# A change to a kernel

A Trainium2 kernel in Tile. Each change is traced through the code before it is run; then its result is given, and at the end why.

## The inputs

From the reference program:

~~~python
D_MODEL = 2048
BATCH = 1
SEQ = 512
DEPTH = 1
CHUNK = 64
N_META = 16
HEAD_DIM = 128
D_ATTN = D_MODEL // 2
ATTN_HEADS = D_ATTN // HEAD_DIM
POOL_WINDOWS = (2, 4, 8, 16)
N_POOL_GROUPS = len(POOL_WINDOWS)
D_POOL = D_MODEL // 2
POOL_GROUP_DIM = D_POOL // N_POOL_GROUPS
D_FF = 11 * D_MODEL // 4
CONV_WIDTH = 3
Q_BLOCK = 128
EPS = 1e-6
SPLIT_SIZES = (D_ATTN, D_ATTN, D_ATTN, ATTN_HEADS, D_POOL, D_MODEL, D_MODEL)
SPLIT_IDX = tuple(int(i) for i in np.cumsum(SPLIT_SIZES)[:-1])
D_IN = sum(SPLIT_SIZES)
F_OFF = 3 * D_ATTN
kernel_name = 'hybrid_fox_pool_convffn'
_drawn_inputs = setup_inputs
def setup_inputs(seed: int = 0) -> dict:
    key = jax.random.key(seed)
    ks = jax.random.split(key, 18)
    f32 = jnp.float32
    nrm = lambda k, shape, s: jax.random.normal(k, shape, f32) * s
    gain = lambda k, n: jnp.ones((DEPTH, n), f32) + nrm(k, (DEPTH, n), 0.02)
    b_in = nrm(ks[4], (DEPTH, D_IN), 0.02)
    f_bias = jax.random.uniform(ks[5], (DEPTH, ATTN_HEADS), f32, 1.0, 5.0)
    b_in = b_in.at[:, F_OFF:F_OFF + ATTN_HEADS].add(f_bias)
    return {
        'x': nrm(ks[0], (BATCH, SEQ, D_MODEL), 1.0),
        'meta_tokens': nrm(ks[1], (N_META, D_MODEL), 1.0),
        'mix_pre_g': gain(ks[2], D_MODEL),
        'w_in': nrm(ks[3], (DEPTH, D_MODEL, D_IN), D_MODEL ** -0.5),
        'b_in': b_in,
        'w_attn_o': nrm(ks[6], (DEPTH, D_ATTN, D_MODEL), D_ATTN ** -0.5),
        'pool_w': nrm(ks[7], (DEPTH, N_POOL_GROUPS, POOL_GROUP_DIM, POOL_GROUP_DIM), POOL_GROUP_DIM ** -0.5),
        'pool_scale': jnp.ones((DEPTH, D_POOL), f32) + nrm(ks[8], (DEPTH, D_POOL), 0.1),
        'w_pool_o': nrm(ks[9], (DEPTH, D_POOL, D_MODEL), D_POOL ** -0.5),
        'w_out': nrm(ks[10], (DEPTH, D_MODEL, D_MODEL), D_MODEL ** -0.5),
        'mix_post_g': gain(ks[11], D_MODEL),
        'ffn_pre_g': gain(ks[12], D_MODEL),
        'w_ffn_up': nrm(ks[13], (DEPTH, D_MODEL, 2 * D_FF), D_MODEL ** -0.5),
        'ffn_conv_w': nrm(ks[14], (DEPTH, CONV_WIDTH, 2 * D_FF), CONV_WIDTH ** -0.5),
        'ffn_conv_b': nrm(ks[15], (DEPTH, 2 * D_FF), 0.02),
        'w_ffn_down': nrm(ks[16], (DEPTH, D_FF, D_MODEL), D_FF ** -0.5),
        'ffn_post_g': gain(ks[17], D_MODEL),
    }
def setup_inputs(seed=0):
    import zlib
    import numpy as np
    out = dict(_drawn_inputs(seed))
    spreads = {}
    factors = {'mix_pre_g': 2.981,
     'mix_post_g': 3.519,
     'ffn_pre_g': 3.493,
     'ffn_conv_b': 3.475,
     'ffn_post_g': 4.884}
    for name, (base, spread) in spreads.items():
        noise = np.random.default_rng([zlib.crc32(name.encode()), seed]).standard_normal(out[name].shape)
        drawn = base * np.exp(spread * noise) if base else spread * noise
        out[name] = __import__('jax').numpy.asarray(drawn.astype(out[name].dtype))
    for name, factor in factors.items():
        out[name] = (out[name] * factor).astype(out[name].dtype)
    return out
~~~

## The kernel

This version passes the check below.

~~~python
from contextlib import ExitStack
import concourse.bass as bass
import concourse.tile as tile
from concourse import mybir
from concourse._compat import with_exitstack
F32 = mybir.dt.float32
F32R = mybir.dt.float32r
AF = mybir.ActivationFunctionType
OP = mybir.AluOpType
AX = mybir.AxisListType
PSUM = bass.MemoryType.PSUM
DRAM = bass.MemoryType.DRAM
RAW, HI, LO = 5, 4, 4
P = 128
D = 2048
KT = D // P
META = 16
SEQ = 512
L = META + SEQ
T0 = META - 2
NT = L - T0
NA = 258
NB = 256
HB = T0 + NA
H = 8
DFF = 5632
FT = DFF // P
GRP = 4
NG = FT // GRP
EPS = 1e-6
NEG = -1e30
SCALE = P ** -0.5
C_BIN = 0
C_G = [64, 80, 96, 112]
C_W = 128
C_B = C_W + 3 * 88
C_PS = C_B + 88
C_BF = C_PS + 8
C_N = C_BF + 1
def f32(ap):
    return ap.bitcast(F32)
@with_exitstack
def block(ctx, tc, xT, win, wf, wao, wpw, wpo, wout, wup, wdn, consts, out):
    nc = tc.nc
    ctx.enter_context(tc.manual_schedule())
    act, dve, pool, pe = nc.scalar, nc.vector, nc.gpsimd, nc.tensor
    cp = ctx.enter_context(tc.tile_pool(name="const", bufs=1))
    fp = ctx.enter_context(tc.tile_pool(name="act", bufs=70))
    wp = ctx.enter_context(tc.tile_pool(name="wts", bufs=2))
    sp = ctx.enter_context(tc.tile_pool(name="small", bufs=4))
    pp = ctx.enter_context(tc.tile_pool(name="psum", bufs=2, space=PSUM))
    dp = ctx.enter_context(tc.tile_pool(name="dram", bufs=1, space=DRAM))
    def F(name, dt=F32, n=L):
        return fp.tile([P, n], dt, name=name, tag="F")
    def mm_ps(name):
        return pp.tile([P, 1024], F32, name=name, tag="mm", bufs=3)
    def s_ps(name):
        return pp.tile([P, 512], F32, name=name, tag="s", bufs=2)
    cs = cp.tile([P, C_N], F32, name="cs")
    def col(i, n=1):
        return cs[:, i:i + n]
    order = []
    for h in range(H):
        order += [("in", h), ("in", 8 + h), ("in", 16 + h)]
    LAG = 4
    for i in range(16 + LAG):
        if i < 16:
            order.append(("in", 32 + i))
        if i >= LAG and (i - LAG) % 2 == 0:
            order.append(("ao", (i - LAG) // 2))
    order += [("in", 24 + j) for j in range(8)]
    LAG2 = 2
    for i in range(16 + LAG2):
        if i < 16:
            order.append(("in", 48 + i))
        if i == 0:
            order.append(("pw",))
        if i >= LAG2 and (i - LAG2) % 2 == 0:
            order.append(("po", (i - LAG2) // 2))
    order += [("out", i) for i in range(16)] * 2
    NH = 5
    ups = lambda f0, f1: [("up", s * FT + f) for f in range(f0, f1) for s in (0, 1)]
    order += ups(0, NH) * 2
    for g in range(NG):
        if g + 1 < NG:
            order += ups(max(NH, (g + 1) * GRP), (g + 2) * GRP)
        order += [("dn", g, m) for m in range(4)]
    srcs = {
        "in": lambda m: win[m], "ao": lambda c: wao[c], "pw": lambda: wpw, "po": lambda c: wpo[c],
        "out": lambda m: wout[m], "up": lambda m: wup[m], "dn": lambda g, m: wdn[g, m],
    }
    raws, ready = [], []
    at = {"load": 0, "conv": 0, "use": 0}
    NL = 2 * len(order)
    def load_next():
        n = at["load"]
        if n < NL:
            key = order[n // 2]
            raw = wp.tile([P, 1024], F32, name="wraw", tag="wraw", bufs=RAW)
            c = 1024 * (n % 2)
            nc.sync.dma_start(raw, srcs[key[0]](*key[1:])[:, c:c + 1024])
            raws.append(raw)
            at["load"] += 1
    def convert_next(copy=act.copy):
        n = at["conv"]
        if n < NL - 8:
            if n == at["load"]:
                load_next()
            raw = raws[n]
            raws[n] = None
            hi = wp.tile([P, 1024], F32R, name="whi", tag="whi", bufs=HI)
            lo = wp.tile([P, 1024], F32R, name="wlo", tag="wlo", bufs=LO)
            copy(hi, raw)
            dve.tensor_tensor(lo, raw, f32(hi), op=OP.subtract)
            ready.append((hi, lo))
            at["conv"] += 1
    def weights(*key, ahead=1):
        n = at["use"]
        assert order[n] == key, (order[n], key)
        at["use"] += 1
        while at["conv"] < min(NL - 8, 2 * n + 2 + (2 if ahead else -1)):
            convert_next()
        while at["load"] < min(NL, 2 * n + 2 + 2 * ahead + RAW):
            load_next()
        def w(t):
            if t >= 8 and ahead:
                while at["conv"] < min(NL - 8, 2 * n + 5):
                    convert_next()
            c = P * (t % 8)
            hi, lo = ready[2 * n + t // 8]
            return hi[:, c:c + P], lo[:, c:c + P]
        return w
    def last_weights(i):
        at["quarter"] = at.get("quarter", 2 * NL - 2 * 4 * 2)
        while at["quarter"] < min(2 * NL, 2 * NL - 16 + i + 5):
            q = at["quarter"]
            raw = raws[q // 2][:, 512 * (q % 2):512 * (q % 2 + 1)]
            hi, lo = F("dh", F32R, 512), F("dl", F32R, 512)
            split(raw, hi, lo)
            last_w.append((hi, lo))
            at["quarter"] += 1
            while at["load"] < min(NL, q // 2 + 1 + RAW):
                load_next()
        return last_w[i]
    last_w = []
    class Side:
        def __init__(self):
            self.gens, self.wait = [], 0.0
        def add(self, gen):
            self.gens.append(gen)
        def tick(self, us):
            if self.gens:
                self.wait -= us
            while self.gens and self.wait <= 0:
                try:
                    self.wait += next(self.gens[0])
                except StopIteration:
                    self.gens.pop(0)
        def finish(self):
            while self.gens:
                self.wait = 0.0
                self.tick(0.0)
    side = Side()
    def split(src, hi, lo):
        act.copy(hi, src)
        dve.tensor_tensor(lo, src, f32(hi), op=OP.subtract)
    def mm3(parts, nk, w, x):
        us = sum(3 * (xs.stop - xs.start) / 2330.0 for _, xs in parts)
        for k in range(nk):
            wh, wl = w(k)
            xh, xl = x(k)
            for j, (a, b) in enumerate(((wh, xh), (wh, xl), (wl, xh))):
                for po, xs in parts:
                    pe.matmul(po, a, b[:, xs], start=k == 0 and j == 0, stop=k == nk - 1 and j == 2)
            side.tick(us)
    ones = cp.tile([P, P], F32, name="ones")
    pool.memset(ones, 1.0)
    ident = cp.tile([P, P], F32, name="ident")
    pool.affine_select(ident, ones, [[1, P]], OP.is_equal, 0.0, base=0, channel_multiplier=-1)
    def rstd_from(accs, dst, n, ps=None):
        if ps is None:
            ps, c0 = s_ps("ps_rs"), 0
            parts = [(slice(0, n), slice(0, n))]
        else:
            c0, parts = 248, FULL
        for po, c in parts:
            for j, t in enumerate(accs):
                pe.matmul(ps[:, po], ones, t[:, c], start=j == 0, stop=j == len(accs) - 1)
        a, s = F("rs_a", n=n), F("rs_s", n=n)
        dve.tensor_scalar(a, ps[:, c0:c0 + n], 1.0 / D, EPS, op0=OP.mult, op1=OP.add)
        act.activation(s, a, AF.Sqrt)
        dve.reciprocal(dst, s)
        dve.tensor_tensor(s, a, dst, op=OP.mult)
        dve.scalar_tensor_tensor(s, s, -0.5, dst, op0=OP.mult, op1=OP.mult)
        dve.scalar_tensor_tensor(dst, s, 1.5, dst, op0=OP.add, op1=OP.mult)
    FULL = [(slice(248, 512), slice(0, 264)), (slice(512, 776), slice(264, 528))]
    TAIL = [(slice(254, 512), slice(T0, HB)), (slice(512, 768), slice(HB, L))]
    wfr = cp.tile([P, KT * H + KT], F32, name="wfr")
    xr = [F("xr") for _ in range(KT)]
    nc.sync.dma_start(wfr, wf)
    for k in range(KT):
        nc.sync.dma_start(xr[k], xT[k])
        if k in (1, 7, 13, 15):
            load_next()
        if k == 2:
            nc.sync.dma_start(cs, consts)
    warm = sp.tile([P, 1], F32, name="warm", bufs=1)
    dve.memset(warm, 0.0)
    act.activation(warm, warm, AF.Identity)
    wf_s2 = [wp.tile([P, 8, P], F32R, name="wf_s", tag="wlo", bufs=LO) for _ in range(2)]
    wfr3 = wfr[:, :KT * H].rearrange("p (k m) -> p k m", m=H)
    dve.memset(f32(wf_s2[0]), 0.0)
    pool.memset(f32(wf_s2[1]), 0.0)
    def split_f(t):
        src = wfr3[:, 8 * t:8 * t + 8]
        act.copy(wf_s2[t][:, :, 0:H], src)
        dve.tensor_tensor(wf_s2[t][:, :, 32:32 + H], src, f32(wf_s2[t][:, :, 0:H]), op=OP.subtract)
    xh = [F("xh", F32R) for _ in range(KT)]
    xl = [F("xl", F32R) for _ in range(KT)]
    xacc = [F("acc"), F("acc")]
    sq = {}
    def square_sum(k):
        if k >= 2:
            (pool if k % 2 else dve).tensor_tensor(xacc[k % 2], xacc[k % 2], sq.pop(k), op=OP.add)
    pf, pq = [s_ps("pf"), s_ps("pf")], mm_ps("pq")
    w_f = lambda k: wf_s2[k // 8][:, k % 8]
    w_q = None
    for k in range(KT):
        g = wfr[:, KT * H + k:KT * H + k + 1]
        if k == 0:
            split_f(0)
        act.activation(xh[k], xr[k], AF.Identity, scale=g)
        dve.scalar_tensor_tensor(xl[k], xr[k], g, f32(xh[k]), op0=OP.mult, op1=OP.subtract)
        if k == 1:
            w_q = weights("in", 0, ahead=0)
            split_f(1)
        if k < 2:
            act.activation(xacc[k], xr[k], AF.Square)
        else:
            sq[k] = F("sq")
            if k % 2:
                pool.tensor_tensor(sq[k], xr[k], xr[k], op=OP.mult)
            else:
                act.activation(sq[k], xr[k], AF.Square)
        if k >= 3:
            square_sum(k - 3)
        for j, b in enumerate((xh, xl)):
            for po, xs in zip(pf, (slice(0, 264), slice(264, L))):
                pe.matmul(po[:, :264], w_f(k), b[k][:, xs], start=k == 0 and j == 0, stop=k == KT - 1 and j == 1)
        for kk in ((), (0, 1))[k == 1] if k < 2 else (k,):
            for j, (a, b) in enumerate(((0, xh), (0, xl), (1, xh))):
                for po, xs in TAIL:
                    pe.matmul(pq[:, po], w_q(kk)[a], b[kk][:, xs], start=kk == 0 and j == 0,
                              stop=kk == KT - 1 and j == 2)
        if k == 7:
            convert_next()
    for k in range(KT - 3, KT):
        square_sum(k)
    pq = pq[:, 254:768]
    rstd = cp.tile([P, L], F32, name="rstd")
    c_dram = dp.tile([H, L], F32, name="c_dram")
    ccol = cp.tile([P, 4, H], F32, name="ccol")
    ccol2 = cp.tile([2, H], F32, name="ccol2")
    cmeta = cp.tile([2, H, META], F32, name="cmeta")
    def norm_x():
        yield 7.0
        rstd_from(xacc, rstd, L, mm_ps("ps_rs"))
    def forget():
        fx, fa, fb, fc = (F(n)[:H] for n in ("fx", "fa", "fb", "fc"))
        for e in range(2):
            c = slice(264 * e, 264 * e + 264)
            act.copy(fa[:, c], pf[e][32:32 + H, :264])
            dve.tensor_tensor(fx[:, c], fa[:, c], pf[e][:H, :264], op=OP.add)
        dve.tensor_tensor(fx, fx, rstd[:H], op=OP.mult)
        act.activation(fx, fx, AF.Identity, bias=cs[:H, C_BF:C_BF + 1])
        act.activation(fa, fx, AF.Abs)
        yield 2.0
        act.activation(fa, fa, AF.Exp, scale=-1.0)
        dve.tensor_scalar(fb, fa, 1.0, None, op0=OP.add)
        act.activation(fc, fb, AF.Ln)
        yield 2.0
        dve.tensor_scalar(fb, fb, -1.0, None, op0=OP.add)
        dve.tensor_tensor(fa, fa, fb, op=OP.subtract)
        dve.tensor_tensor(fc, fc, fa, op=OP.add)
        dve.scalar_tensor_tensor(fx, fx, 0.0, fc, op0=OP.min, op1=OP.subtract)
        yield 2.0
        cur, nxt = fx, fa
        sh = 1
        while sh < L:
            dve.tensor_copy(nxt[:, :sh], cur[:, :sh])
            dve.tensor_tensor(nxt[:, sh:], cur[:, sh:], cur[:, :L - sh], op=OP.add)
            cur, nxt = nxt, (fb if nxt is fa else fa)
            sh *= 2
            yield 2.0
        nc.gpsimd.dma_start(c_dram, cur)
        nc.gpsimd.dma_start(cmeta, c_dram[:, :META].unsqueeze(0).to_broadcast([2, H, META]))
        yield 12.0
        pc = s_ps("pc")
        for i in range(4):
            pe.transpose(pc[:, 8 * i:8 * i + 8], cur[:, META + P * i:META + P * (i + 1)], ident[:H, :H])
        dve.tensor_copy(ccol, pc[:, :32].rearrange("p (i h) -> p i h", h=H))
        pc2 = s_ps("pc2")
        pe.transpose(pc2[:2, :H], cur[:, T0:META], ident[:H, :H])
        dve.tensor_copy(ccol2, pc2[:2, :H])
    def proj(name, w, full):
        ps = mm_ps(name)
        parts = FULL if full else TAIL
        mm3([(ps[:, po], xs) for po, xs in parts], KT, w, lambda k: (xh[k], xl[k]))
        return ps[:, 248:776] if full else ps[:, 254:768]
    vmeta = cp.tile([P, H, META], F32, name="vmeta")
    ah, al = [None] * H, [None] * H
    s2 = cp.tile([2, H, META], F32, name="s2")
    def qkv(h):
        r = {}
        def evac(nm, base, full, ps):
            cols = slice(0, L) if full else slice(T0, L)
            b = col(C_BIN + base + h)
            t = F("t_" + nm)
            dve.tensor_tensor(t[:, cols], ps, rstd[:, cols], op=OP.mult)
            if nm == "v":
                act.activation(t, t, AF.Identity, bias=b)
                r["v"] = t
                dve.tensor_copy(vmeta[:, h, :], t[:, :META])
            else:
                hi, lo = F(nm + "h", F32R), F(nm + "l", F32R)
                act.activation(hi[:, cols], t[:, cols], AF.Identity, bias=b)
                dve.scalar_tensor_tensor(lo[:, cols], t[:, cols], b, f32(hi[:, cols]), op0=OP.add, op1=OP.subtract)
                r[nm] = (hi, lo)
        todo = []
        for nm, base, full in (("q", 0, False), ("k", 8, True), ("v", 16, True)):
            if h == 0 and nm == "q":
                todo.append((nm, base, full, pq))
                continue
            todo.append((nm, base, full, proj("p" + nm, weights("in", base + h), full)))
            if h == 0 and nm == "k":
                side.finish()
                side.add(forget())
            for e in todo:
                evac(*e)
            todo = []
        return r
    def crow_load(h):
        crow = F("crow")
        nc.gpsimd.dma_start(crow, c_dram[h:h + 1, :].to_broadcast([P, L]))
        return crow
    def normalise(s, st, nk):
        dve.reciprocal(st[:, 3:4], st[:, 2:3])
        dve.tensor_scalar(s[:, :nk], s[:, :nk], st[:, 3:4], None, op0=OP.mult)
    def attention(h, r):
        crow = crow_load(h)
        yield 3.0
        qh, ql = r["q"]
        kh, kl = r["k"]
        vT = r["v"]
        vh, vl = F("vh", F32R, SEQ), F("vl", F32R, SEQ)
        vmh = sp.tile([META, P], F32R, name="vmh", bufs=2)
        vml = sp.tile([META, P], F32R, name="vml", bufs=2)
        pv = s_ps("pv")
        for j in range(4):
            pe.transpose(pv[:, P * j:P * (j + 1)], vT[:, META + P * j:META + P * (j + 1)], ident)
        split(pv, vh, vl)
        pvm = s_ps("pvm")
        pe.transpose(pvm[:META, :P], vT[:, :META], ident)
        split(pvm[:META, :P], vmh, vml)
        yield 2.0
        p2 = s_ps("p2")
        for j, (a, b) in enumerate(((qh, kh), (qh, kl), (ql, kh))):
            pe.matmul(p2[:, :256], a[:, T0:T0 + P], b[:, :256], start=j == 0, stop=j == 2)
        dve.tensor_copy(s2[:, h, :], p2[:2, :META])
        yield 1.5
        probs = [None] * 4
        for i in (3, 2, 1, 0):
            q0 = META + P * i
            nk = q0 + P
            dd = F("dd")
            act.activation(dd[:, :nk], crow[:, :nk], AF.Identity, scale=-1.0, bias=ccol[:, i, h:h + 1])
            pool.affine_select(dd[:, q0:nk], dd[:, q0:nk], [[-1, P]], OP.is_ge, NEG, base=0, channel_multiplier=1)
            if i < 3:
                ps = s_ps("ps")
                parts = [(ps[:, :max(nk, 256)], slice(0, max(nk, 256)))]
                pss = ps[:, :nk]
            else:
                ps = mm_ps("ps3")
                parts = [(ps[:, po], xs) for po, xs in FULL]
                pss = ps[:, 248:776]
            for j, (a, b) in enumerate(((qh, kh), (qh, kl), (ql, kh))):
                for po, xs in parts:
                    pe.matmul(po, a[:, q0:nk], b[:, xs], start=j == 0, stop=j == 2)
            s = F("s")
            dve.scalar_tensor_tensor(s[:, :nk], pss, SCALE, dd[:, :nk], op0=OP.mult, op1=OP.add)
            st = sp.tile([P, 4], F32, name="st", bufs=6)
            dve.reduce_max(st[:, 0:1], s[:, :nk], axis=AX.X)
            dve.tensor_scalar(st[:, 1:2], st[:, 0:1], -1.0, None, op0=OP.mult)
            act.activation(s[:, :nk], s[:, :nk], AF.Exp, bias=st[:, 1:2], accum_out=st[:, 2:3])
            probs[i] = (s, st, nk)
            yield 2.6
            if i < 3:
                normalise(*probs[i + 1])
        normalise(*probs[0])
        yield 2.5
        pth, ptl = [None] * 4, [None] * 4
        for j in (3, 2, 1, 0):
            pt = (s_ps if j % 2 else mm_ps)("pt")
            for i in range(j, 4):
                pe.transpose(pt[:, P * i:P * (i + 1)], probs[i][0][:, META + P * j:META + P * (j + 1)], ident)
            hi, lo = F("pth", F32R, SEQ), F("ptl", F32R, SEQ)
            if j == 3:
                pool.memset(f32(hi[:, 256:384]), 0.0)
                pool.memset(f32(lo[:, 256:384]), 0.0)
            split(pt[:, P * j:512], hi[:, P * j:], lo[:, P * j:])
            pth[j], ptl[j] = hi, lo
            yield 1.4
        pm = s_ps("pm")
        for i in range(4):
            pe.transpose(pm[:META, P * i:P * (i + 1)], probs[i][0][:, :META], ident)
        mh, ml = F("pth", F32R, SEQ), F("ptl", F32R, SEQ)
        split(pm[:META], mh[:META], ml[:META])
        yield 3.0
        pa = s_ps("pa")
        steps = [(vmh, vml, mh[:META], ml[:META], 0)]
        for j in range(4):
            c = slice(P * j, P * (j + 1))
            steps.append((vh[:, c], vl[:, c], pth[j], ptl[j], min(P * j, 256)))
        for n, (a, b, c, d, q0) in enumerate(steps):
            for j, (u, w) in enumerate(((a, c), (a, d), (b, c))):
                pe.matmul(pa[:, q0:], u, w[:, q0:], start=n == 0 and j == 0, stop=n == 4 and j == 2)
        ah[h], al[h] = F("ah", F32R), F("al", F32R)
        split(pa, ah[h][:, META:], al[h][:, META:])
        yield 0
    def meta_queries():
        d2 = cp.tile([2, H, META], F32, name="d2")
        dve.tensor_tensor(d2, ccol2.unsqueeze(2).to_broadcast([2, H, META]), cmeta, op=OP.subtract)
        dve.scalar_tensor_tensor(s2, s2, SCALE, d2, op0=OP.mult, op1=OP.add)
        pool.affine_select(s2, s2, [[0, H], [-1, META]], OP.is_ge, NEG, base=T0, channel_multiplier=1)
        m2 = cp.tile([2, H], F32, name="m2")
        z2 = cp.tile([2, H], F32, name="z2")
        dve.reduce_max(m2, s2, axis=AX.X)
        dve.tensor_tensor(s2, s2, m2.unsqueeze(2).to_broadcast([2, H, META]), op=OP.subtract)
        act.activation(s2, s2, AF.Exp)
        dve.reduce_sum(z2, s2, axis=AX.X)
        dve.reciprocal(z2, z2)
        dve.tensor_tensor(s2, s2, z2.unsqueeze(2).to_broadcast([2, H, META]), op=OP.mult)
        mask = cp.tile([P, H, 2], F32, name="mask")
        m1 = cp.tile([P, H, 2], F32, name="m1")
        on = ones[:, :16].rearrange("p (h q) -> p h q", q=2)
        pool.affine_select(m1, on, [[-META, H], [0, 2]], OP.is_ge, 0.0, base=0, channel_multiplier=1)
        pool.affine_select(mask, m1, [[META, H], [0, 2]], OP.is_ge, 0.0, base=META - 1, channel_multiplier=-1)
        yield 4.0
        pt = s_ps("pt2")
        pe.transpose(pt[:, :2], s2.rearrange("q h k -> q (h k)"), ident[:2, :2])
        bd = cp.tile([P, H, 2], F32, name="bd")
        dve.tensor_tensor(bd, pt[:, :2].unsqueeze(1).to_broadcast([P, H, 2]), mask, op=OP.mult)
        vm = cp.tile([P, P], F32, name="vm")
        pvm = s_ps("pvm2")
        pe.transpose(pvm[:, :P], vmeta.rearrange("p h k -> p (h k)"), ident)
        dve.tensor_copy(vm, pvm[:, :P])
        yield 4.0
        pa = s_ps("pa2")
        pe.matmul(pa[:, :16], vm, bd.rearrange("p h q -> p (h q)"), start=True, stop=True)
        for h in range(H):
            split(pa[:, 2 * h:2 * h + 2], ah[h][:, T0:META], al[h][:, T0:META])
        yield 0
    def last_attention(h, r):
        yield from attention(h, r)
        yield from meta_queries()
    side.add(norm_x())
    for h in range(H):
        r = qkv(h)
        side.add(attention(h, r) if h < H - 1 else last_attention(h, r))
    def gate(name, m):
        return gate_act(proj(name, weights("in", m), False), m)
    def gate_act(ps, m):
        t = F("gt")
        dve.tensor_tensor(t[:, T0:], ps, rstd[:, T0:], op=OP.mult)
        act.activation(t[:, T0:], t[:, T0:], AF.Sigmoid, bias=col(C_BIN + m))
        return t
    def half_proj(name, w, i, xs_h, xs_l):
        ps = mm_ps(name)
        mm3([(ps[:, po], xs) for po, xs in TAIL], 8, lambda k: w(8 * (i % 2) + k), lambda k: (xs_h[k], xs_l[k]))
        return ps[:, 254:768]
    mp, sig = [], {}
    for i in range(16 + LAG):
        if i < 16:
            sig[i] = gate("pga", 32 + i)
        if i >= LAG:
            j = i - LAG
            if j == 0:
                side.finish()
            if j % 2 == 0:
                w = weights("ao", j // 2)
            ps = half_proj("pao", w, j, ah, al)
            m = sig.pop(j)
            dve.tensor_tensor(m[:, T0:], m[:, T0:], ps, op=OP.mult)
            mp.append(m)
    yh, yl = [], []
    dh, dl = {}, {}
    def pool_out(g, w):
        for a in range(2):
            ps = mm_ps("py")
            mm3([(ps[:, po], xs) for po, xs in TAIL], 2, lambda k: w(4 * g + 2 * a + k),
                lambda k: (dh[2 * g + k], dl[2 * g + k]))
            s = col(C_PS + 2 * g + a)
            hi, lo = F("yh", F32R), F("yl", F32R)
            act.activation(hi[:, T0:], ps[:, 254:768], AF.Identity, scale=s)
            dve.scalar_tensor_tensor(lo[:, T0:], ps[:, 254:768], s, f32(hi[:, T0:]), op0=OP.mult, op1=OP.subtract)
            yh.append(hi)
            yl.append(lo)
    for j in range(8):
        ps = proj("pu", weights("in", 24 + j), True)
        u, d = F("u"), F("d")
        win_ = 2 << (j // 2)
        dve.tensor_tensor(u, ps, rstd, op=OP.mult)
        act.activation(u, u, AF.Identity, bias=col(C_BIN + 24 + j))
        a, sh, v = u, 1, 0
        while sh < win_:
            b = F("us")
            if win_ < 16:
                v += sh
                dve.tensor_tensor(b[:, v:], a[:, v:], a[:, v - sh:L - sh], op=OP.add)
            else:
                dve.tensor_copy(b[:, :sh], a[:, :sh])
                dve.tensor_tensor(b[:, sh:], a[:, sh:], a[:, :L - sh], op=OP.add)
            a, sh = b, sh * 2
        dve.scalar_tensor_tensor(d[:, T0:], a[:, T0:], 1.0 / win_, u[:, T0:], op0=OP.mult, op1=OP.subtract)
        if win_ == 16:
            dve.scalar_tensor_tensor(d[:, T0:T0 + 1], a[:, T0:T0 + 1], 1.0 / (T0 + 1), u[:, T0:T0 + 1],
                                     op0=OP.mult, op1=OP.subtract)
        dh[j], dl[j] = F("dh", F32R), F("dl", F32R)
        split(d[:, T0:], dh[j][:, T0:], dl[j][:, T0:])
    HALF = [(0, NA, T0), (NA, NB, HB)]
    mh, ml = [None] * KT, [None] * KT
    def split_m(e, ks):
        o, n, c = HALF[e]
        for k in ks:
            if e == 0:
                mh[k], ml[k] = F("mh", F32R), F("ml", F32R)
            split(mp[k][:, c:c + n], mh[k][:, c:c + n], ml[k][:, c:c + n])
    for i in range(16 + LAG2):
        if i < 16:
            ps = proj("pgp", weights("in", 48 + i), False)
            if i == 0:
                w = weights("pw")
                for g in range(4):
                    pool_out(g, w)
            sig[i] = gate_act(ps, 48 + i)
        if i >= LAG2:
            j = i - LAG2
            if j % 2 == 0:
                w = weights("po", j // 2)
            ps = half_proj("ppo", w, j, yh, yl)
            t = sig.pop(j)
            dve.tensor_tensor(t[:, T0:], t[:, T0:], ps, op=OP.mult)
            dve.tensor_tensor(mp[j][:, T0:], mp[j][:, T0:], t[:, T0:], op=OP.add)
        if i >= 16:
            split_m(0, range(14) if i == 16 else (14, 15))
    def split_m_later():
        for k in range(KT):
            yield 1.0
            split_m(1, [k])
    side.add(split_m_later())
    r_dram = dp.tile([KT, P, SEQ], F32, name="r_dram")
    hb = [[], []]
    rs2 = rstd[:, T0:]
    def mixer_out(e):
        o, n, c = HALF[e]
        mix = []
        acc = F("acc2")
        for i in range(KT):
            w = weights("out", i)
            ps = s_ps("pw")
            mm3([(ps[:, :n], slice(c, c + n))], KT, w, lambda k: (mh[k], ml[k]))
            t = F("mix", n=NA)
            act.copy(t[:, :n], ps[:, :n])
            mix.append(t)
            if i == 0:
                act.activation(acc[:, :n], ps[:, :n], AF.Square)
            else:
                sq = F("sq2", n=NA)
                act.activation(sq[:, :n], ps[:, :n], AF.Square)
                dve.tensor_tensor(acc[:, :n], acc[:, :n], sq[:, :n], op=OP.add)
        return mix, acc
    def mixer_norm(e, mix, acc, pace):
        o, n, c = HALF[e]
        yield 4.0
        rs1, acc2 = F("rs1", n=NA), F("acc3", n=NA)
        xs = [None] * (KT + 3)
        def x_load(i):
            if i < KT:
                xs[i] = F("x2", n=NA)
                nc.sync.dma_start(xs[i][:, :n], xT[i][:, c:c + n])
        for i in range(3):
            x_load(i)
        rstd_from([acc], rs1[:, :n], n)
        rows = []
        for i in range(KT + 2):
            yield pace
            if i < KT:
                t = mix[i]
                dve.scalar_tensor_tensor(t[:, :n], t[:, :n], col(C_G[1] + i), rs1[:, :n], op0=OP.mult, op1=OP.mult)
            if i >= 2:
                p, hl, g, sq = rows[i - 2]
                dve.scalar_tensor_tensor(hl[:, NA:NA + n], p[:, :n], g, f32(hl[:, :n]), op0=OP.mult, op1=OP.subtract)
                if i > 2:
                    pool.tensor_tensor(acc2[:, :n], acc2[:, :n], sq[:, :n], op=OP.add)
                rows[i - 2] = None
            if i < KT:
                pool.tensor_tensor(t[:, :n], t[:, :n], xs[i][:, :n], op=OP.add)
                xs[i] = None
                x_load(i + 3)
                rows.append((t, F("h2", F32R, 516), col(C_G[2] + i), F("sq3", n=NA) if i else acc2))
                s = max(c, META)
                nc.sync.dma_start(r_dram[i][:, s - META:c + n - META], t[:, s - c:n])
            if 1 <= i <= KT:
                p, hl, g, sq = rows[i - 1]
                act.activation(hl[:, :n], p[:, :n], AF.Identity, scale=g)
                act.activation(sq[:, :n], p[:, :n], AF.Square)
                hb[e].append(hl)
        yield 3.0
        rstd_from([acc2], rs2[:, o:o + n], n)
    st = mixer_out(0)
    side.finish()
    side.add(mixer_norm(0, *st, 4.3))
    st = mixer_out(1)
    side.finish()
    side.add(mixer_norm(1, *st, 2.1))
    yacc = [None] * KT
    def combine(zg, zv, f, acts):
        v, g = F("cv", n=SEQ), F("cv", n=SEQ)
        ms = ((zg, g, f), (zv, v, FT + f))
        for z, a, m in ms:
            act.activation(a, z[:, 2:NT], AF.Identity, scale=col(C_W + 2 * 88 + m), bias=col(C_B + m))
        yield 1.5
        for z, a, m in ms:
            dve.scalar_tensor_tensor(a, z[:, 1:NT - 1], col(C_W + 88 + m), a, op0=OP.mult, op1=OP.add)
        for z, a, m in ms:
            dve.scalar_tensor_tensor(a, z[:, 0:SEQ], col(C_W + m), a, op0=OP.mult, op1=OP.add)
        act.activation(g, g, AF.Gelu_apprx_tanh)
        yield 2.0
        dve.tensor_tensor(g, g, v, op=OP.mult)
        yield 0.7
        hi, lo = F("fh", F32R, SEQ), F("fl", F32R, SEQ)
        split(g, hi, lo)
        acts.append((hi, lo))
        yield 0.1
    def up_half(e, m, z):
        o, n, c = HALF[e]
        w = weights("up", m)
        ps = s_ps("pu0")
        mm3([(ps[:, :n], slice(0, n))], KT, w,
            lambda k: (hb[e][k][:, :n], hb[e][k][:, NA:NA + n]))
        dve.tensor_tensor(z[:, o:o + n], ps[:, :n], rs2[:, o:o + n], op=OP.mult)
    def up_full(m):
        w = weights("up", m)
        ps = mm_ps("pup")
        for k in range(KT):
            wh, wl = w(k)
            for j in range(3):
                a = (wh, wh, wl)[j]
                b = (0, NA, 0)[j]
                for e, (o, n, c) in enumerate(HALF):
                    pe.matmul(ps[:, 254 + o:254 + o + n], a, hb[e][k][:, b:b + n],
                              start=k == 0 and j == 0, stop=k == KT - 1 and j == 2)
            side.tick(3 * NT / 2330.0)
        z = F("z")
        dve.tensor_tensor(z[:, :NT], ps[:, 254:768], rs2, op=OP.mult)
        return z
    acts = [[] for _ in range(NG)]
    def up_group(g):
        for f in range(max(NH, g * GRP), (g + 1) * GRP):
            zg, zv = up_full(f), up_full(FT + f)
            side.add(combine(zg, zv, f, acts[g]))
    zs = {}
    for e in range(2):
        if e == 1:
            side.finish()
        for f in range(NH):
            for m in (f, FT + f):
                if e == 0:
                    zs[m] = F("z")
                up_half(e, m, zs[m])
            if e == 1:
                side.add(combine(zs.pop(f), zs.pop(FT + f), f, acts[f // GRP]))
    def down(g, m4, xs, c0, n, sink):
        w = weights("dn", g, m4)
        for a in range(4):
            ps = s_ps("pd") if a % 2 else mm_ps("pdm")
            mm3([(ps[:, :n], slice(c0, c0 + n))], GRP, lambda k: w(4 * a + k), lambda k: xs[k])
            sink(4 * m4 + a, ps[:, :n])
    def accumulate(i, ps):
        if yacc[i] is None:
            yacc[i] = F("yacc", n=SEQ)
            act.copy(yacc[i], ps)
        else:
            dve.tensor_tensor(yacc[i], yacc[i], ps, op=OP.add)
    for g in range(NG - 1):
        up_group(g + 1)
        assert len(acts[g]) == GRP
        for m4 in range(4):
            down(g, m4, acts[g], 0, SEQ, accumulate)
        acts[g] = None
    side.finish()
    def final(c0, accs, rr):
        yield 4.0
        rs3 = F("rs3", n=256)
        rstd_from(accs, rs3, 256)
        ys = [yacc[i][:, c0:c0 + 256] for i in range(KT)]
        def scale(eng, i):
            if c0:
                eng.tensor_tensor(ys[i], ys[i], rs3, op=OP.mult)
            else:
                dve.scalar_tensor_tensor(ys[i], ys[i], col(C_G[3] + i), rs3, op0=OP.mult, op1=OP.mult)
        def add_out(eng, i):
            eng.tensor_tensor(ys[i], ys[i], rr[i // 2][:, 256 * (i % 2):256 * (i % 2) + 256], op=OP.add)
            nc.sync.dma_start(out[i][:, c0:c0 + 256], ys[i])
        for i in range(0, KT - 1, 3):
            for f in (scale, add_out):
                for j, eng in enumerate((dve, dve, pool) if c0 else (dve, pool, pool)):
                    f(eng, i + j)
            yield 2.2
        for f in (scale, add_out):
            f(dve, KT - 1)
    act.activation(warm, warm, AF.Sqrt)
    wl_ = [None] * KT
    for e in range(2):
        c0 = 256 * e
        acc = F("acc4", n=256)
        accs, todo = [acc], []
        def square(i, y):
            sq = F("sq4", n=256) if i else acc
            act.activation(sq, y, AF.Square)
            if e:
                act.activation(y, y, AF.Identity, scale=col(C_G[3] + i))
            if i >= KT - 3:
                accs.append(sq)
            elif i:
                (dve if i % 2 else pool).tensor_tensor(acc, acc, sq, op=OP.add)
        for i in range(KT):
            if e == 0:
                wl_[i] = last_weights(i)
            wh, wl = wl_[i]
            ps = s_ps("pd") if i % 2 else mm_ps("pdm")
            mm3([(ps[:, :256], slice(c0, c0 + 256))], GRP,
                lambda k: (wh[:, P * k:P * (k + 1)], wl[:, P * k:P * (k + 1)]), lambda k: acts[NG - 1][k])
            y = yacc[i][:, c0:c0 + 256]
            dve.tensor_tensor(y, y, ps[:, :256], op=OP.add)
            todo.append((i, y))
            if i >= 2:
                square(*todo.pop(0))
        for t in todo:
            square(*t)
        rr = []
        for i in range(0, KT, 2):
            rr.append(F("rr", n=SEQ))
            nc.sync.dma_start(rr[-1].rearrange("p (a n) -> p a n", a=2),
                              r_dram[i:i + 2, :, c0:c0 + 256].rearrange("a p n -> p a n"))
        side.add(final(c0, accs, rr))
    side.finish()
_ORDER = ["xT", "win", "wf", "wao", "wpw", "wpo", "wout", "wup", "wdn", "consts"]
def _arrange(inputs):
    import numpy as np
    a = {k: np.asarray(v) for k, v in inputs.items()}
    r = np.concatenate([a["meta_tokens"], a["x"][0]], axis=0)
    w_in, b_in = a["w_in"][0], a["b_in"][0]
    cols = np.r_[0:3072, 3080:8200]
    def stationary(w):
        k, m = w.shape
        return w.reshape(k // P, P, m // P, P).transpose(2, 1, 0, 3)
    def pairs(w):
        s = stationary(w)
        return s.reshape(s.shape[0] // 2, 2, P, s.shape[2], P).transpose(0, 2, 1, 3, 4)
    def vec(v):
        return v.reshape(-1, P).T
    wd = a["w_ffn_down"][0].reshape(NG, GRP, P, 4, 4, P).transpose(0, 3, 2, 4, 1, 5)
    bf = np.zeros((P, 1), b_in.dtype)
    bf[:H, 0] = b_in[3072:3080]
    consts = np.concatenate(
        [vec(b_in[cols])] + [vec(a[n]) for n in ("mix_pre_g", "mix_post_g", "ffn_pre_g", "ffn_post_g")]
        + [vec(a["ffn_conv_w"][0][j]) for j in range(3)] + [vec(a["ffn_conv_b"][0]), vec(a["pool_scale"][0]), bf],
        axis=1)
    pw = np.stack([stationary(a["pool_w"][0][g]).transpose(1, 0, 2, 3) for g in range(4)])
    res = {
        "xT": r.T.reshape(KT, P, L),
        "win": stationary(w_in[:, cols]).reshape(64, P, 2048),
        "wf": np.concatenate([w_in[:, 3072:3080].reshape(KT, P, H).transpose(1, 0, 2).reshape(P, KT * H),
                              vec(a["mix_pre_g"][0])], axis=1),
        "wao": pairs(a["w_attn_o"][0]).reshape(8, P, 2048),
        "wpw": pw.transpose(1, 0, 2, 3, 4).reshape(P, 2048),
        "wpo": pairs(a["w_pool_o"][0]).reshape(8, P, 2048),
        "wout": stationary(a["w_out"][0]).reshape(KT, P, 2048),
        "wup": stationary(a["w_ffn_up"][0]).reshape(2 * FT, P, 2048),
        "wdn": wd.reshape(NG, 4, P, 2048),
        "consts": consts,
    }
    return {k: np.ascontiguousarray(v) for k, v in res.items()}
def kernel(**inputs):
    import numpy as np
    import concourse.bacc as bacc
    from concourse.bass_utils import run_bass_kernel_spmd
    arrays = _arrange(inputs)
    nc = bacc.Bacc("TRN2", target_bir_lowering=False, num_devices=1)
    args = [nc.dram_tensor(n, arrays[n].shape, F32, kind="ExternalInput").ap() for n in _ORDER]
    out = nc.dram_tensor("out", (KT, P, SEQ), F32, kind="ExternalOutput").ap()
    with tile.TileContext(nc) as tc:
        block(tc, *args, out)
    r = run_bass_kernel_spmd(nc, [arrays], core_ids=[0])
    got = r.results[0]["out"]
    return np.ascontiguousarray(got.transpose(2, 0, 1).reshape(1, SEQ, D))
~~~

## The check

Each version is built for the chip and then run in the instruction-level simulator with its race detector on. The run must end, and the outputs must be finite and agree with the reference within bounds. A version can fail by a data race, a semaphore race, a deadlock, NaN or inf, wrong values, a read of memory that it has not written, or a refusal by the build. The simulator fills memory that was never written with NaN and refuses most reads of bytes that still belong to an earlier tile. Tile gives a tile its slot at its first write; tiles of one tag take their slots in the order in which the code first writes them, while other ready work may be reordered; a deadlock over slots is found when the kernel is built. The race detector takes semaphore waits and drains, with what follows from them, as order. Queue order serves between TensorE's matmuls and transposes, except in the row-tile case below; on another engine it does not order a compute instruction's write after an earlier compute instruction's read, whatever the distance. It also counts as data races, when nothing orders them, two engines on one PSUM bank and 32-partition quadrant, reads included; two matmuls from different row tiles of one tiling mode into one bank and quadrant; and two Pool instructions in which different Q7 cores both read or both write the same 16 partitions, the cores being counted from each operand's start partition. A wait on an engine's compute instruction covers its earlier compute instructions. Most reads of SBUF or PSUM bytes last written under another tensor's name are refused, padding included.

## Change 1, to the kernel above

~~~diff
--- before.py
+++ after.py
@@ -10,7 +10,8 @@
 AX = mybir.AxisListType
 PSUM = bass.MemoryType.PSUM
 DRAM = bass.MemoryType.DRAM
-RAW, HI, LO = 5, 4, 4
+RAW, HI, LO = 6, 4, 4
+NOUT = 6
 P = 128
 D = 2048
 KT = D // P
@@ -45,7 +46,7 @@
     ctx.enter_context(tc.manual_schedule())
     act, dve, pool, pe = nc.scalar, nc.vector, nc.gpsimd, nc.tensor
     cp = ctx.enter_context(tc.tile_pool(name="const", bufs=1))
-    fp = ctx.enter_context(tc.tile_pool(name="act", bufs=70))
+    fp = ctx.enter_context(tc.tile_pool(name="act", bufs=68))
     wp = ctx.enter_context(tc.tile_pool(name="wts", bufs=2))
     sp = ctx.enter_context(tc.tile_pool(name="small", bufs=4))
     pp = ctx.enter_context(tc.tile_pool(name="psum", bufs=2, space=PSUM))
@@ -77,7 +78,9 @@
             order.append(("pw",))
         if i >= LAG2 and (i - LAG2) % 2 == 0:
             order.append(("po", (i - LAG2) // 2))
-    order += [("out", i) for i in range(16)] * 2
+    out_steps = [(i, (0,)) for i in (0, 1)] + [(i, (0, 1)) for i in range(2, NOUT)]
+    out_steps += [(i, (0,)) for i in range(NOUT, KT)] + [(i, (1,)) for i in (0, 1, *range(NOUT, KT))]
+    order += [("out", i) for i, _ in out_steps]
     NH = 5
     ups = lambda f0, f1: [("up", s * FT + f) for f in range(f0, f1) for s in (0, 1)]
     order += ups(0, NH) * 2
@@ -263,8 +266,9 @@
     ccol2 = cp.tile([2, H], F32, name="ccol2")
     cmeta = cp.tile([2, H, META], F32, name="cmeta")
     def norm_x():
-        yield 7.0
-        rstd_from(xacc, rstd, L, mm_ps("ps_rs"))
+        dve.tensor_tensor(xacc[0], xacc[0], xacc[1], op=OP.add)
+        yield 8.0
+        rstd_from(xacc[:1], rstd, L, mm_ps("ps_rs"))
     def forget():
         fx, fa, fb, fc = (F(n)[:H] for n in ("fx", "fa", "fb", "fc"))
         for e in range(2):
@@ -561,24 +565,27 @@
     r_dram = dp.tile([KT, P, SEQ], F32, name="r_dram")
     hb = [[], []]
     rs2 = rstd[:, T0:]
-    def mixer_out(e):
-        o, n, c = HALF[e]
-        mix = []
-        acc = F("acc2")
-        for i in range(KT):
-            w = weights("out", i)
-            ps = s_ps("pw")
-            mm3([(ps[:, :n], slice(c, c + n))], KT, w, lambda k: (mh[k], ml[k]))
-            t = F("mix", n=NA)
-            act.copy(t[:, :n], ps[:, :n])
-            mix.append(t)
-            if i == 0:
-                act.activation(acc[:, :n], ps[:, :n], AF.Square)
+    mix = [[None] * KT for _ in range(2)]
+    macc = [None, None]
+    def mixer_out(i, es):
+        w = weights("out", i)
+        if len(es) == 2:
+            big = mm_ps("pw2")
+            pss = [big[:, 254:512], big[:, 512:768]]
+        else:
+            pss = [s_ps("pw")[:, :HALF[es[0]][1]]]
+        mm3([(ps, slice(HALF[e][2], HALF[e][2] + HALF[e][1])) for e, ps in zip(es, pss)], KT, w,
+            lambda k: (mh[k], ml[k]))
+        for e, ps in zip(es, pss):
+            n = HALF[e][1]
+            t = mix[e][i] = F("mix", n=NA)
+            act.copy(t[:, :n], ps)
+            sq = F("sq2", n=NA)
+            act.activation(sq[:, :n], ps, AF.Square)
+            if macc[e] is None:
+                macc[e] = sq
             else:
-                sq = F("sq2", n=NA)
-                act.activation(sq[:, :n], ps[:, :n], AF.Square)
-                dve.tensor_tensor(acc[:, :n], acc[:, :n], sq[:, :n], op=OP.add)
-        return mix, acc
+                dve.tensor_tensor(macc[e][:, :n], macc[e][:, :n], sq[:, :n], op=OP.add)
     def mixer_norm(e, mix, acc, pace):
         o, n, c = HALF[e]
         yield 4.0
@@ -617,12 +624,13 @@
                 hb[e].append(hl)
         yield 3.0
         rstd_from([acc2], rs2[:, o:o + n], n)
-    st = mixer_out(0)
+    for n, (i, es) in enumerate(out_steps):
+        mixer_out(i, es)
+        if n == KT - 1:
+            side.finish()
+            side.add(mixer_norm(0, mix[0], macc[0], 2.7))
     side.finish()
-    side.add(mixer_norm(0, *st, 4.3))
-    st = mixer_out(1)
-    side.finish()
-    side.add(mixer_norm(1, *st, 2.1))
+    side.add(mixer_norm(1, mix[1], macc[1], 2.1))
     yacc = [None] * KT
     def combine(zg, zv, f, acts):
         v, g = F("cv", n=SEQ), F("cv", n=SEQ)
~~~

### Trace

1. Hunks in order.
- `RAW` 5→6: tag `wraw` gains one slot of [128,1024] fp32; the load-ahead bounds in `weights` and `last_weights` grow. `NOUT = 6` is new.
- `fp` bufs 70→68: tag `F` loses two slots of 528×4 = 2112 B.
- `out_steps` replaces 32 `("out", i)` keys in `order`.
- `norm_x`: new DVE add `xacc[0] += xacc[1]`, yield 8.0, `rstd_from` gets one accumulator.
- `mixer_out(i, es)`: both halves may share one `mm` PSUM tile; `macc[e]` is the first `sq2`; tags `F`, `mm`, `s`.
- Driver loop: `mixer_norm(0)` added after step 15 with pace 2.7, `mixer_norm(1)` at the end.

2. SBUF bytes per partition. Before: F 70×2112 = 147840, wraw 20480. After: F 68×2112 = 143616, wraw 24576. The sum goes from 168320 to 168192, 128 B less. No space question remains.

3. `order`. `out_steps` has 2+4+10+12 = 28 entries: (0,(0)), (1,(0)), (2..5,(0,1)), (6..15,(0)), (0,(1)), (1,(1)), (6..15,(1)). Both `order` and the driver iterate this list, so `assert order[n] == key` holds. Half 0 gets i = 0..15 by n = 15, half 1 gets 2..5, 0, 1, 6..15: all sixteen. At `n == KT - 1`, `mix[0]` is full.

4. `wraw` with six slots. In `weights`, load n is issued up to 2n+4+RAW while conv stands at 2n+4, so loads lead conversions by exactly RAW. The slot that a load needs belongs to a raw tile whose conversion is already written. In `last_weights`, the bound `q // 2 + 1 + RAW` at even q asks for the slot of raw q//2 while its second half is unsplit; that split needs only two F slots and is independent of the sync queue until the `rr` loads, which come later. Closed by that independence.

5. `norm_x`. The first `side.tick` falls in `proj("pk")` for h = 0, after the last `square_sum`. So `xacc[1]` (last written by Pool, k = 15) and `xacc[0]` (DVE, k = 14) are complete in program order, and Tile places the waits. Both are [128,528] fp32 from partition 0, a legal DVE pair. The ones-matmul of the sum equals the former two-step accumulation; each FULL part now has `start` and `stop` on one matmul in its own bank. `side.finish()` after "k" runs `rstd_from` before any `evac` reads `rstd`.

6. Is half 1 of `mh`/`ml` written before step n = 2 reads it? `split_m_later` yields 1.0 before each k, so k is split once the accumulated time reaches about k+1. One tick of a half-0 step is 3×258/2330 = 0.332; 32 ticks in steps 0 and 1 give 10.63. That covers k = 0..9 (threshold 10). Step 2 ticks 3×514/2330 = 0.662 after each k's matmuls. Before the matmuls of k the time is 10.63+0.662k. The first tick also counts, since `self.gens` is non-empty; `side.wait` was left at 0 or slightly below by the earlier `finish`. For k = 10: 17.2 ≥ 11. For k = 15: 20.6 ≥ 16. All splits precede their readers, with a margin over 4.

7. PSUM of `pw2`. `big[:, 254:512]` is 258 columns in bank 0, `big[:, 512:768]` 256 columns in bank 1; moving slices are 14:272 and 272:528, the shapes of `TAIL`. Each group's `start` clears only its own bank, as the Trainium skill, "PSUM — Partial Sum Buffer", states for the zero region. Both readers are ACT, after the last matmul. Single steps use `s_ps("pw")[:, :258]` or `[:, :256]`. `macc[1]` is `sq2` of step 2, written `[:, :256]`; `rstd_from([acc], ..., 256)` reads `t[:, 0:256]`, only written columns.

8. F slots: what is live at the start of the out phase? `xh`/`xl` die after `pgp` 15, `yh`/`yl` after `ppo` 15. `mh`, `ml`: 32 slots, held to step 27. `mp`: 16, each freed by `split_m(1, [k])`. Total 48. Steps 0, 1 add `mix` ×2 and `macc[0]` while ten `mp` go. All `mp` are gone in step 2. At n = 15: 32 + 16 `mix[0]` + 4 `mix[1]` + 2 `macc` = 54, plus a transient `sq2`.

9. Steps 16..27 with `mixer_norm(0)`. Twelve steps × 16 × 0.330 = 63.3 time units; the generator needs 4 + 18×2.7 + 3 = 55.6, and ends in step 26. It converts `mix[0][i]` into `h2`, one for one with overlap. At row i live are: `mix[0]` from i−2 or so up (t of row i−2 is freed in trip i before the new allocations), `h2` up to i−1 (first written one trip later), so about 16+1 or +2; `rs1`, `acc3`, three `x2`, one or two `sq3`; `macc[0]` is freed. Row i runs at time 4+2.7(i+1): row 12 at 39.1, step 23 in progress, `mix[1]` = 4+7 = 11. Sum: 32 + 11 + `macc[1]` 1 + `rs1`, `acc3` 2 = 46. In trip 12, counted exactly: t10 is freed by the `lo` write, `x2` 12 freed, `x2` 15 loaded: three `x2` (13, 14, 15); t11..t15 = 5; `h2` 0..11 = 12; `sq3` 11 = 1. Total 67. A following `mix` write in step 23 (ends at 42.2, after trip 13 at 41.8): after trip 13, `x2` 2, t 4, `h2` 13, `sq3` 1 = 20, plus 46 = 66; `mix` 67, `sq2` 68. It fits exactly.

10. Inside trip 13, no allocation precedes the frees: t11, `sq3` 11 and `x2` 13 go, then `h2` 12 and `sq3` 12 come. Trip 11 (36.4): base 45 with `mix[1]` = 10, local 21: 66; step 22 ends at 36.9: `mix` 67, `sq2` 68, then `sq2` is freed, 67. Trip 12 keeps 67 (three freed, three taken). Trip 14 (44.5): base 47, `x2` 1, t 3, `h2` 14, `sq3` 1 = 66. Trip 15 (47.2): 0+2+15+1 = 65; step 24 ends at 47.5: 66, 67. Trip 16: t15, 16 `h2`, `sq3`, base 48 less `rs1`: 65. Later: 32+16+16+`macc`+`acc3` or `rs_a`/`rs_s`+`sq2` stays at or below 68: `rstd_from` in step 26 sees `mix[1]` = 14, so 32+16+14+1+3 = 66; step 27: 32+16+16+1+1 = 66. The peak is 68 of 68.

11. Earlier phases under 68. At `split_m(0, range(14))` (i = 16): `yh`/`yl` 16, `mp` 16, `sig` 15 one, `mh`/`ml` 28 = 61. At i = 0 of the pool-gate loop: 32 x + 16 `mp` + 16 d = 64; `pool_out` g = 0 writes four y tiles, and d 0..3 are freed only after the a = 1 matmuls, which precede the second pair: peak 66. The `pu` loop at j = 7: 48 + 14 + `u`, two `us`, `d`: 66. Gate loop: 32 x + 16 a + up to 16 `sig`/`mp` + 1: 65. Attention at h = 7 with side work: 32 x + 12–14 a, eight q/k/v-type tiles, four `s`, ten `pth`/`ptl`: around 66 to 68, depending on pacing. FFN: 32 `hb`... `h2` tiles, 16 `yacc`, 8+8 `acts`, `z` and `cv` 4–6: near 68 as well. These two are not counted exactly and remain open.

12. Weighing. Order, PSUM banks, the half-1 splits and `norm_x` all close. The riskiest new access is step 2's read of `mh[k][:, 272:528]`, closed by `split_m(1, [k])` running at time k+1, ahead of its reader. The remaining risk is a slot deadlock on tag `F` at 68: the out phase peaks at exactly 68, and attention and FFN lie close to it without an exact count. The forecast is a pass, with a build-time deadlock as the main alternative.

Verdict before the run: it passes the check (chance of passing: 57 in 100).

### Result

The version passed the check.

## Why change 1 passed

A near version read memory that it had not written, or went out of bounds:

~~~text
RuntimeError: Attempt to read data for sbuf tensor acc2_11017 (id: 1017) accessed memory that's potentially conflicting with
  - dd_1168 (line 55, id: 165)
  - yh_8263 (line 55, id: 816)
~~~

From that version to this one:

~~~diff
--- before.py
+++ after.py
@@ -567,5 +567,5 @@
     rs2 = rstd[:, T0:]
     mix = [[None] * KT for _ in range(2)]
-    macc = [F("acc2"), F("acc2")]
+    macc = [None, None]
     def mixer_out(i, es):
         w = weights("out", i)
@@ -581,7 +581,9 @@
             t = mix[e][i] = F("mix", n=NA)
             act.copy(t[:, :n], ps)
-            sq = F("sq2", n=NA) if i else macc[e]
+            sq = F("sq2", n=NA)
             act.activation(sq[:, :n], ps, AF.Square)
-            if i:
+            if macc[e] is None:
+                macc[e] = sq
+            else:
                 dve.tensor_tensor(macc[e][:, :n], macc[e][:, :n], sq[:, :n], op=OP.add)
     def mixer_norm(e, mix, acc, pace):
~~~

The reorder most easily breaks the start of each half's sum of squares. `out_steps` opens with `(0,(0,))`, `(1,(0,))`, `(2,(0,1))`, so half 1 first appears at i = 2 and reaches i = 0 only at step 16. The lines `if macc[e] is None:` / `macc[e] = sq` make the first square of each half the accumulator, whatever its i. `macc[1]` is the `sq2` of step 2, written `[:, :256]` before step 3 adds to it.

The near version has `macc = [F("acc2"), F("acc2")]`, `sq = F("sq2", n=NA) if i else macc[e]` and `if i:`. At step 2 the add `dve.tensor_tensor(macc[e][:, :n], macc[e][:, :n], sq[:, :n], ...)` reads `macc[1]`, which nothing has written. The message does not say which `acc2` is `acc2_11017`. It is `macc[1]`: every read of `macc[0]`, at `[:, :258]`, follows its write of the same columns at step 0. `dd_1168` and `yh_8263` are earlier tiles of tag `F` on those bytes.

The deciding rule, that most reads of SBUF or PSUM bytes last written under another tensor's name are refused, comes from the check and the message; the order comes from the code. The original kernel also seeds by index, with `if i == 0:`, protected there by `for i in range(KT)` starting each half at 0. A chip run: not run.

The trace in hindsight. The forecast was right. Step 7 decided it: "`macc[1]` is `sq2` of step 2". Step 12 ranked the `mh` read as riskiest; the near version broke at `macc`.

False steps:
- Step 4, "so loads lead conversions by exactly RAW": not in every call. The `ahead=0` call converts up to 1 and loads up to 8, so load 7 needs the slot of raw 1, which is converted only at `if k == 7:`. The last `weights` call (2n = NL - 10) loads up to NL while conversion stops at NL - 8, so `last_weights` finds nothing left to load. Those later conversions and splits do not depend on the waiting loads, so the conclusion stands.
- Step 5, "`side.finish()` after "k" runs `rstd_from`": it is issued earlier, at tick 12 of 16 in `proj("pk")` (8.0/0.680 = 11.8).
- Step 10, trip 15 "= 65", then "66, 67": `rs1` is last read in that trip, so 64, 65, 66.
- Step 11, `pu` at j = 7 "66": `d` is first written with one `us` live, so 62+3 = 65.
- Step 11, gate loop "+ 1: 65": the sixteen `sig`/`mp` tiles already include the newest gate, and after `side.finish()` at `j == 0` the loop body writes no other `F` tile, so 64.

The peak of 68 recounts. Step 11 guessed the attention and FFN counts; the pass settles that 68 `F` slots build without deadlock.

To carry over. When a change reorders or merges loop steps, check every accumulator that is seeded by a test on the loop index: list the order in which each accumulator is actually visited and confirm that its first visit writes it and does not add to it.
